# A change to a kernel

A Trainium2 kernel in raw Bass. Each change is traced through the code before it is run; then its result is given, and at the end why.

## The inputs

From the reference program:

~~~python
D_MODEL = 1024
BATCH = 1
SEQ = 512
DEPTH = 2
DEC_BATCH = 8
DEC_SEQ = 4
PAST_LEN = 2048
PAGE_SIZE = 128
F32 = jnp.float32
BRANCH_WIDTH = D_MODEL // 2
N_BRANCH = 4
A_HEAD_DIM = 64
A_HEADS = BRANCH_WIDTH // A_HEAD_DIM
A_KV_HEADS = A_HEADS // 2
IDX_HEADS = 8
IDX_DIM = 64
TOPK_MAX = 256
Q_BLOCK = 128
R_HEADS = 4
R_DK = BRANCH_WIDTH // R_HEADS
R_DV = BRANCH_WIDTH // R_HEADS
R_CHUNK = 128
ROPE_BASE = 10000.0
H_HEADS = 4
H_DK = 128
H_DV = BRANCH_WIDTH // H_HEADS
H_CHUNK = 64
MIN_FORGET = 1e-30
M_HEAD_DIM = 64
M_HEADS = BRANCH_WIDTH // M_HEAD_DIM
M_INNER = M_HEADS * M_HEAD_DIM
M_GROUPS = 2
M_STATE = 128
M_CONV = 4
M_CHUNK = 128
M_CONV_DIM = M_INNER + 2 * M_GROUPS * M_STATE
D_FF = -(-8 * D_MODEL // (3 * 256)) * 256
RMS_EPS = 1e-6
GN_EPS = 1e-6
MASK_VALUE = -1e30
SPLIT_POINTS = tuple(sum(SPLIT_SIZES[:i + 1]) for i in range(len(SPLIT_SIZES) - 1))
D_IN = sum(SPLIT_SIZES)
kernel_name = 'hybrid_dsa_retnet_hgrn2_mamba2_step'
~~~

The reference program's inputs, by name, type and shape:

~~~text
x_prompt: float32 [1, 512, 1024]
x_sample: float32 [8, 4, 1024]
cache_k: float32 [2, 160, 128, 4, 64]
cache_v: float32 [2, 160, 128, 4, 64]
cache_kidx: float32 [2, 160, 128, 64]
state_ret: float32 [2, 8, 4, 128, 128]
state_hgrn: float32 [2, 8, 4, 128, 128]
state_ssm: float32 [2, 8, 8, 64, 128]
state_conv: float32 [2, 8, 3, 1024]
page_table: int32 [8, 16]
norm1_g: float32 [2, 1024]
w_in: float32 [2, 1024, 11344]
q_norm_g: float32 [2, 64]
k_norm_g: float32 [2, 64]
lb_param: float32 [2, 512]
hgrn_norm_g: float32 [2, 128]
A_log: float32 [2, 8]
dt_bias: float32 [2, 8]
D_skip: float32 [2, 8]
conv_w: float32 [2, 4, 1024]
conv_b: float32 [2, 1024]
ssm_norm_g: float32 [2, 512]
w_branch: float32 [2, 4, 512, 1024]
w_out: float32 [2, 1024, 1024]
norm2_g: float32 [2, 1024]
w_gu: float32 [2, 1024, 5632]
w_down: float32 [2, 2816, 1024]
~~~

## The kernel

This version passes the check below. Parts that the changes do not touch are left out, as marked.

~~~python
from contextlib import ExitStack
import numpy as np
import concourse.bass as bass
from concourse import mybir
ALU = mybir.AluOpType
ACT = mybir.ActivationFunctionType
F32 = mybir.dt.float32
I32 = mybir.dt.int32
AX = mybir.AxisListType.X
P = 128
DM = 1024
SEQ = 512
DEPTH = 2
NB = 8
TS = 4
NS = NB * TS
# ... lines 17 to 35 left out
for _n, _w in (("ident", 128), ("ones", 128), ("after", 128), ("tri", 128), ("lv_sum", 7 * 128), ("tri_s", 32), ("after_s", 32),
               ("seqhot", 8), ("qmask", 256), ("lv_mask", 6 * 32), ("lns", 1), ("rdec", 4 * 128), ("rq", 4), ("rk", 4), ("rdec_s", 4 * 32), ("rq_s", 4),
               ("rk_s", 4), ("cos", 5 * 64), ("sin", 5 * 64), ("neg", 128), ("neg_s", 32), ("eps", 1),
               ("rep", 2 * 128), ("wsel", 2 * NS), ("hsel", 8), ("sum4", NS), ("block", 1), ("rk_ht", 1)):
# ... lines 40 to 43 left out
def constants():
# ... lines 45 to 59 left out
    put("seqhot", (t[:, None] // TS) == np.arange(NB)[None])
# ... lines 61 to 107 left out
    put("hsel", (r[:, None] // TS) % 8 == np.arange(8)[None])
# ... lines 109 to 115 left out
def trunk(nc, inp, out):
    es = ExitStack()
    with es:
        sems, stage_sems, stage_stack, group = {}, {}, [None], [None]
        group_sems = {}
        def S(name):
            if name in LAYER_SEMS:
                if name not in sems:
                    sems[name] = es.enter_context(nc.semaphore(name))
                return sems[name]
            if group[0] is not None:
                own, lent = group_sems[group[0]], group_sems.get({"d": "a", "f": "b"}.get(group[0]), {})
                if name not in own:
                    own[name] = list(lent.values())[len(own)] if len(own) < len(lent) else es.enter_context(nc.semaphore(name))
                return own[name]
            if name not in stage_sems:
                stage_sems[name] = stage_stack[0].enter_context(nc.semaphore(name))
            return stage_sems[name]
# ... lines 134 to 180 left out
        def bc(ap, axis, n):
            u = ap.unsqueeze(axis)
            shape = list(u.shape)
            shape[axis] = n
            return u.broadcast_to(shape)
# ... lines 186 to 200 left out
        ps = [es.enter_context(nc.psum_tensor(f"ps{i}", [P, 512], F32)) for i in range(8)]
# ... lines 202 to 205 left out
        def K(name):
            return cst[:, C[name][0]:C[name][0] + C[name][1]]
        ident, ones, tri, after = K("ident"), K("ones"), K("tri"), K("after")
        eps = K("eps")
# ... lines 210 to 257 left out
        J = {name: i for i, (name, _, _) in enumerate(jobs)}
# ... lines 259 to 262 left out
        def stream(sp, upto, l):
            for j in range(issued[0], min(upto, len(jobs))):
# ... lines 265 to 278 left out
                elif name[:2] == "wo":
                    src = inp["w_out"][lay].rearrange("o (c p) n -> p (o c) n", p=P)[:, :, at * 512:at * 512 + 512]
                    sp.dma_start(dst, src).then_inc(S(f"weights_in{j % 2}"), 16)
                elif name[:2] == "gu":
# ... lines 283 to 286 left out
                elif name[:2] == "dn":
# ... lines 288 to 291 left out
                elif name == "ikiw":
# ... lines 293 to 367 left out
        def take_act(act, k):
# ... lines 369 to 379 left out
            elif name == "akv" and in_strips(k):
# ... lines 381 to 383 left out
            elif name == "aq":
                ins = act.activation(keep_at["qn"][0:m, at, :], bank[0:m, :], ACT.Copy)
            elif name == "akv":
                act.activation(keep_at["kn"][0:m, at, :], bank[0:m, 0:256], ACT.Copy)
                ins = act.activation(keep_at["vn"][0:m, at, :], bank[0:m, 256:512], ACT.Copy)
            elif name == "iq":
                ins = act.activation(keep_at["iqT"][:, at // P, t], bank[:, 0:HALF], ACT.Copy)
            elif name == "ikiw":
# ... lines 392 to 395 left out
            elif name[:4] == "gate":
# ... lines 397 to 406 left out
            else:
# ... lines 408 to 415 left out
                elif name == "c0":
# ... lines 417 to 479 left out
        def take_to(who, eng, upto):
            for k in range(done[who], upto):
                if who == "act" and table[k][0][:4] == "gate" and table[k][5] == "act":
                    last = [i for i in range(k) if table[i][5] == "dve" and
                            table[i][0][3:] == table[k][0][5:]]
                    if last:
                        eng.wait_ge(S("taken_dve"), taken_by(last[-1])[1])
# ... lines 487 to 493 left out
        class Share:
            def __init__(self, last, weights):
                self.a = {w: starts_at[0] for w in ("pe", "act", "dve")}
                self.a0, self.b = starts_at[0], starts[END[last]]
                self.cum = np.cumsum(weights) / np.sum(weights)
                self.p = {"pe": 0, "act": 0, "dve": 0}
                self.last = last
# ... lines 501 to 505 left out
            def end(self, who, eng):
                assert self.p[who] in (0, len(self.cum)) or who == "dve", (who, self.p[who], len(self.cum))
                finish_to(who, eng, self.last)
        starts_at = [0]
        def prologue():
            ar = Arena(arena, 0, AN)
            xnat = ar.take(5, DM)
            with nc.Block() as block:
# ... lines 514 to 536 left out
                def _(act):
# ... lines 538 to 542 left out
                    act.activation(lbt[:, :], lbt[:, :], ACT.Exp).then_inc(S("lb_exp"), 1)
                @block.vector
                def _(dve):
# ... lines 546 to 549 left out
                    vch.link(dve, dve.tensor_scalar(rows_at[:, :], rows_at[:, :], 32.0, K("block"), ALU.mult, ALU.add))
# ... lines 551 to 585 left out
        def rms_act(act, nth):
# ... lines 587 to 590 left out
            act.activation(rstd, rstd, ACT.Exp, scale=-0.5).then_inc(S(f"rstd_ready{nth}"), 1)
# ... lines 592 to 607 left out
        def stage_a(l):
# ... lines 609 to 655 left out
            with Part("a_turn", "a", 1) as a_turn:
                @a_turn.vector
                def _(dve):
                    for a, nh, ss, g, sem in ((qn, 8, ssq, gq, "q"), (kn, 4, ssk, gk, "k")):
# ... lines 660 to 664 left out
                        vch.link(dve, dve.tensor_tensor(a2, a2, bc(ss, 2, 64), ALU.mult))
                        dve.tensor_tensor(a2, a2, bc(g, 1, 5 * nh), ALU.mult).then_inc(S(sem + "_normed"), 1)
# ... lines 667 to 671 left out
                def _(act):
                    for i, ss in enumerate((ssq, ssk)):
                        act.wait_ge(S("qk_sq"), i + 1)
                        ach.link(act, act.activation(ss, ss, ACT.Ln, bias=eps, scale=1.0 / 64))
                        act.activation(ss, ss, ACT.Exp, scale=-0.5).then_inc(S("qk_rstd"), 1)
# ... lines 677 to 689 left out
                def _(pe):
# ... lines 691 to 694 left out
                    for g in range(10):
# ... lines 696 to 705 left out
                        for i, (t0, m) in enumerate(tiles):
                            if g < 4:
                                src = qn[0:m, i, g * P:g * P + P]
                            elif g < 8:
# ... lines 710 to 740 left out
            with Part("a_attend", "a", 2) as a_attend:
# ... lines 742 to 745 left out
                def _(pe):
                    share.point("pe", pe)
                    a_attend.enter("pe", pe)
                    for i in range(NT):
                        L = (i + 1) * P
                        q0 = i * P
                        for hp in range(4):
                            if hp >= 2:
                                pe.wait_ge(S("idx_relu"), 8 * i + 2 * hp - 2)
                            elif i:
# ... lines 756 to 798 left out
                def _(act):
                    share.point("act", act)
                    for i in range(NT):
# ... lines 802 to 811 left out
                        def probs(h):
# ... lines 813 to 816 left out
                            act.activation(Pr[:, n % 2, 0:L], St[:, n % 2, 0:L], ACT.Exp, bias=mx[:, n % 2, 0:1],
# ... lines 818 to 838 left out
                def _(dve):
                    for i in range(NT):
# ... lines 841 to 850 left out
                        vch.link(dve, dve.tensor_tensor(score[:, L - P:L], score[:, L - P:L], K("neg"), ALU.add))
                        topk(dve, score[:, 0:L], work[:, 0:L], bias[:, 0:L], m8, TOPK_P if L > TOPK_P else L)
                        vch.link(dve, dve.tensor_tensor(bias[:, L - P:L], bias[:, L - P:L], K("neg"), ALU.add))
# ... lines 854 to 879 left out
        def stage_a_sample(l, idx_at, keep, vn, kTs, iwn, qT, ikT, iqT):
# ... lines 881 to 914 left out
            with Part("a_sample", "a", 3, ("pe", "pool")) as a_sample:
# ... lines 916 to 919 left out
                def _(pool):
# ... lines 921 to 938 left out
                    for q in range(1, 64):
                        if 6 <= q < 38:
                            pool.wait_ge(S("k_turned"), 2 * (q - 6) + 2)
                        elif q >= 38:
# ... lines 943 to 950 left out
                def _(pe):
                    share.point("pe", pe)
                    a_sample.enter("pe", pe)
                    for g in range(2):
                        mm = pe.matmul(ps[4][:, g * 8:g * 8 + 8], K("rep")[0:NS, g * P:g * P + P], iwn[0:NS, 4, :])
# ... lines 956 to 1027 left out
                    for u in range(10):
# ... lines 1029 to 1032 left out
                        pe.matmul(ps[4 + u % 2][:, 0:w], K("rep")[0:NS, g * P:g * P + P], score[0:NS, c * 512:c * 512 + w]).then_inc(S("bias_spread"), 1)
# ... lines 1034 to 1064 left out
                    for b in range(NB):
                        for j in range(2):
                            mm = pe.matmul(ps[0][:, j * 256 + b * 32:j * 256 + b * 32 + 32], Os[:, b, j * P:j * P + P], K("sum4"))
# ... lines 1068 to 1070 left out
                def _(act):
# ... lines 1072 to 1103 left out
                    for g in range(2):
                        act.wait_ge(S("smax_ready"), g + 1)
                        act.activation(St[:, g, :], St[:, g, :], ACT.Exp, bias=mx[:, g:g + 1], accum_out=sm[:, g:g + 1]).then_inc(S("sexp_ready"), 1)
# ... lines 1107 to 1126 left out
                def _(dve):
# ... lines 1128 to 1134 left out
                    for g in range(2):
                        vch.link(dve, dve.tensor_tensor(w8[:, g, :], ps[4][:, g * 8:g * 8 + 8], K("hsel"), ALU.mult))
                        vch.link(dve, dve.tensor_reduce(wcol[:, g:g + 1], w8[:, g, :], AX, ALU.add))
                        ins = dve.tensor_scalar(WS[:, g, :], K("wsel")[:, g * NS:g * NS + NS], wcol[:, g:g + 1], None, ALU.mult)
# ... lines 1139 to 1154 left out
                    vch.link(dve, dve.tensor_tensor(score[0:NS, PAST:LK], score[0:NS, PAST:LK], K("neg_s")[0:NS], ALU.add))
                    topk(dve, score[0:NS], score[0:NS], score[0:NS], m8, TOPK_S)
                    dve.tensor_tensor(score[0:NS, PAST:LK], score[0:NS, PAST:LK], K("neg_s")[0:NS], ALU.add).then_inc(S("bias_ready"), 1)
# ... lines 1158 to 1179 left out
        def stage_retention(l):
# ... lines 1181 to 1199 left out
            with Part("retention", "b", 4) as retention:
                @retention.tensor
                def _(pe):
# ... lines 1203 to 1212 left out
                    for i, (t0, m) in enumerate(tiles):
                        last = i == 4
# ... lines 1215 to 1223 left out
                        if not last:
# ... lines 1225 to 1247 left out
                        if not last:
# ... lines 1249 to 1263 left out
                        if not last:
# ... lines 1265 to 1267 left out
                def _(act):
# ... lines 1269 to 1276 left out
                    for i, (t0, m) in enumerate(tiles):
# ... lines 1278 to 1285 left out
                        act.activation(r, r, ACT.Exp, scale=-0.5).then_inc(S("b_rstd"), 1)
# ... lines 1287 to 1292 left out
                def _(dve):
                    hv = lambda a, m: a[0:m, :].rearrange("p (h d) -> p h d", h=4)
                    L = vch.link
                    def rotate(i):
                        m = tiles[i][1]
                        last = i == 4
                        dve.wait_ge(S(f"b_tile_in{i % 2}"), 16 * (i // 2 + 1))
                        cs = bc(K("cos").rearrange("p (t f) -> p t f", t=5)[0:m, i, :], 1, 4)
                        sn = bc(K("sin").rearrange("p (t f) -> p t f", t=5)[0:m, i, :], 1, 4)
# ... lines 1302 to 1311 left out
                        L(dve, dve.tensor_tensor(hv(qr, m), hv(qr, m), bc(K("rq_s" if last else "rq")[0:m], 2, P), ALU.mult))
                        dve.tensor_tensor(hv(kd[i % 2], m), hv(kr, m), bc(K("rk_s" if last else "rk")[0:m], 2, P), ALU.mult).then_inc(S("b_qk_ready"), 1)
                    share.point("dve", dve)
                    rotate(0)
                    for i, (t0, m) in enumerate(tiles):
                        last = i == 4
                        share.point("dve", dve)
                        dve.wait_ge(S("b_scores"), i + 1)
                        dve.tensor_tensor(A[0:m, 0:4 * m], ps[2][0:m, 0:4 * m], K("rdec_s" if last else "rdec")[0:m], ALU.mult).then_inc(S("b_weights"), 1)
                        share.point("dve", dve)
                        if last:
                            dve.wait_ge(S("b_turn_taken"), i + 1)
                            msk = K("qmask").rearrange("p (b t) -> p b t", b=NB)
                            dve.tensor_tensor(qm.rearrange("p b (h t) -> p b h t", h=4), bc(qT[:, 0:P].rearrange("p (h t) -> p h t", h=4), 1, NB),
                                              bc(msk, 2, 4), ALU.mult).then_inc(S("b_q_masked"), 1)
                            dve.wait_ge(S("b_rows_in"), 16 * 8)
                            dve.tensor_tensor(Vx, bc(v_ht, 1, NB), bc(K("hsel"), 2, P), ALU.mult).then_inc(S("b_v_spread"), 1)
                            dve.wait_ge(S("b_k_turned"), 1)
                            dve.tensor_scalar(kds, ps[4][:, 0:P], K("rk_ht"), None, ALU.mult).then_inc(S("b_kd"), 1)
# ... lines 1331 to 1344 left out
                        nh = 1 if last else 4
# ... lines 1346 to 1351 left out
                        L(dve, dve.tensor_tensor(y, o, bc(mean, 2, P), ALU.subtract))
# ... lines 1353 to 1356 left out
                        L(dve, dve.tensor_tensor(y, y, bc(sq, 2, P), ALU.mult))
                        dve.tensor_tensor(t2[:, 0:nh * P], t2[:, 0:nh * P], g_ht if last else g(i), ALU.mult).then_inc(S("b_y"), 1)
                        share.point("dve", dve)
                        if last:
# ... lines 1361 to 1399 left out
        def stage_hgrn(l):
# ... lines 1401 to 1422 left out
            dec = Es[:, 384:416].rearrange("p (h b) -> p b h", h=4)
# ... lines 1424 to 1432 left out
            lvz = K("lv_sum").rearrange("p (l t) -> p l t", l=7)
            mask = K("lv_mask").rearrange("p (s n) -> p s n", s=6)
            share = Share("wb11", [5] + [3, 3, 4, 4, 4, 3] * 4 + [3, 3, 4, 4, 4])
            with Part("hgrn", "c", 5) as hgrn:
                @hgrn.gpsimd
                def _(pool):
                    pool.memset(A, 0.0).then_inc(S("c_A_zero"), 1)
                    for i in range(4):
# ... lines 1441 to 1443 left out
                        pool.tensor_tensor(g4, g4, bc(ghg, 1, 4), ALU.mult).then_inc(S("c_gain"), 1)
# ... lines 1445 to 1449 left out
                    for half in range(2):
                        for h in range(4):
                            s0 = S0[:, half * 4:half * 4 + 4, h, :]
                            pool.tensor_tensor(s0, s0, bc(dec[:, half * 4:half * 4 + 4, h], 2, P), ALU.mult).then_inc(S("c_state_decayed"), 1)
                @hgrn.tensor
                def _(pe):
# ... lines 1456 to 1509 left out
                    def start_rows():
# ... lines 1511 to 1514 left out
                        for h in range(4):
                            mm = pe.matmul(ps[5][h * NS:h * NS + NS, 0:P], K("after_s")[0:NS], sf(4)[0:NS, h * P:h * P + P])
                        mm.then_inc(S("c_aft"), 1)
                        for h in range(4):
                            w = sf(4)[0:NS, h * P:h * P + P]
                            pe.matmul(ps[0][:, h * 96:h * 96 + 32], w, K("tri_s")[0:NS])
                            pe.matmul(ps[0][:, h * 96 + 32:h * 96 + 96].rearrange("p (s t) -> p s t", s=2), w, lvz[0:NS, 0:2, 0:NS])
                            mm = pe.matmul(ps[0][:, 384 + h * NB:384 + h * NB + NB], w, K("seqhot")[0:NS])
# ... lines 1523 to 1587 left out
                def _(act):
# ... lines 1589 to 1593 left out
                    def take_start(i):
# ... lines 1595 to 1601 left out
                        act.activation(kd[i % 2], ps[5][:, :], ACT.Exp).then_inc(S("c_kexp"), 1)
                    def decays(i, h):
# ... lines 1604 to 1607 left out
                        for half in range(2):
                            act.wait_ge(S("c_z"), 2 * (4 * i + h) + half + 1)
                            act.activation(E[hp][:, h % 2, 4 * half:4 * half + 4].rearrange("p s t -> p (s t)"), ps[(0, 5)[half]][:, :], ACT.Exp).then_inc(S("c_e"), 1)
# ... lines 1611 to 1619 left out
                    for i in range(4):
# ... lines 1621 to 1631 left out
                        else:
# ... lines 1633 to 1636 left out
                            act.activation(kds, ps[5][:, 0:P], ACT.Exp).then_inc(S("c_kexp"), 1)
                            act.wait_ge(S("c_z"), 33)
                            act.wait_ge(S("c_x"), 8)
                            act.activation(Es, ps[0][:, 0:416], ACT.Exp).then_inc(S("c_es"), 1)
# ... lines 1641 to 1649 left out
                        act.activation(sm[:, 1, :], sm[:, 1, :], ACT.Exp, scale=-0.5, bias=K("lns")).then_inc(S("c_rstd"), 1)
# ... lines 1651 to 1663 left out
                    act.activation(sm[:, 1, 0:1], sm[:, 1, 0:1], ACT.Exp, scale=-0.5, bias=K("lns")).then_inc(S("c_rstd"), 1)
# ... lines 1665 to 1671 left out
                def _(dve):
# ... lines 1673 to 1720 left out
                    for i in range(4):
# ... lines 1722 to 1731 left out
                        dve.tensor_tensor(Dm[:, 0:4], ps[1][:, :].rearrange("p (s h n) -> p s h n", s=4, h=4), bc(mask[:, 0:4], 2, 4), ALU.mult)
                        L(dve, dve.tensor_tensor(Dm[:, 4:6], ps[2][:, 0:256].rearrange("p (s h n) -> p s h n", s=2, h=4), bc(mask[:, 4:6], 2, 4), ALU.mult))
# ... lines 1734 to 1784 left out
                    msk = K("qmask").rearrange("p (b t) -> p b t", b=NB)
                    dve.tensor_tensor(qm.rearrange("p b (h t) -> p b h t", h=4), bc(QDs, 1, NB), bc(msk, 2, 4), ALU.mult).then_inc(S("c_q_masked"), 1)
# ... lines 1787 to 1789 left out
                    L(dve, dve.tensor_tensor(Dm[0:NS, 0:3], ps[1][0:NS, 0:384].rearrange("p (s h n) -> p s h n", s=3, h=4), bc(mask[0:NS, 0:3], 2, 4), ALU.mult))
                    dve.wait_ge(S("c_out"), 4)
                    dve.tensor_reduce(As[0:NS], Dm[0:NS, 0:3].rearrange("p s h n -> p h n s"), AX, ALU.add).then_inc(S("c_A"), 1)
                    dve.tensor_tensor(Vx, bc(v_ht, 1, NB), bc(K("hsel"), 2, P), ALU.mult).then_inc(S("c_v_spread"), 1)
# ... lines 1794 to 1808 left out
                def _(sp):
                    last = J["wb11"]
                    for i in range(1, 4):
# ... lines 1812 to 1819 left out
                        if i >= 2:
                            stream(sp, last + i - 2, l)
# ... lines 1822 to 1827 left out
                    stream(sp, last + 1, l)
                    sp.wait_ge(S("c_sp"), 4)
                    sp.dma_start(out["hgrn_prompt"][lay].rearrange("o b h d e -> d (o b h) e"), Sp).then_inc(S("hgrn_stored"), 16)
                    stream(sp, last + 3, l)
        def stage_ssm(l):
# ... lines 1833 to 1849 left out
            with Part("conv", "d", 6) as conv:
# ... lines 1851 to 1854 left out
                def _(dve):
# ... lines 1856 to 1861 left out
                    L(dve, dve.tensor_tensor(ut, dt, bc(dtb, 1, 5), ALU.add))
# ... lines 1863 to 1866 left out
                    dve.scalar_tensor_tensor(a, dt, -1.0, bc(ea, 1, 5), ALU.mult, ALU.mult).then_inc(S("a_ready"), 1)
# ... lines 1868 to 1882 left out
                def _(act):
# ... lines 1884 to 1890 left out
                    act.activation(ea, alog, ACT.Exp)
                    ach.link(act, act.activation(au, au, ACT.Exp, scale=-1.0))
# ... lines 1893 to 1898 left out
                        act.activation(xc[:, c, SEQ:T], accs[:, c % 2, :], ACT.Silu).then_inc(S("conv_taken"), 1)
                        share_c.point("act", act)
                    share_c.end("act", act)
                    act.wait_ge(S("conv_state_turned"), 1)
                    for half in range(2):
                        act.activation(cp[0:3, half * 512:half * 512 + 512], ps[half][0:3, :], ACT.Copy)
                        ins = act.activation(cs[0:24, half * 512:half * 512 + 512], ps[2 + half][0:24, :], ACT.Copy)
                    ins.then_inc(S("conv_state_ready"), 1)
                @conv.tensor
                def _(pe):
                    share_c.point("pe", pe)
                    conv.enter("pe", pe)
                    pe.wait_ge(S("conv_in"), 16)
                    for c in range(8):
                        mm = pe.transpose(ps[4][:, c * 24:c * 24 + 24], cst_in[0:24, c * P:c * P + P], ident[0:24, 0:24])
                    mm.then_inc(S("conv_in_turned"), 1)
                    for c in range(8):
                        share_c.point("pe", pe)
                    share_c.end("pe", pe)
                    pe.wait_ge(S("conv_in_taken"), 1)
                    pe.wait_ge(S("a_ready"), 1)
                    for i in range(4):
                        for n, w in enumerate((tri, after, ones)):
                            pe.matmul(ps[4][:, 256 + i * 24 + n * 8:256 + i * 24 + n * 8 + 8], w, a[:, i, :])
                    for n, w in enumerate((K("tri_s"), K("after_s"))):
                        pe.matmul(ps[4][0:NS, 352 + n * 8:352 + n * 8 + 8], w[0:NS], a[0:NS, 4, :])
                    pe.wait_ge(S("tail_ready"), 1)
                    pe.wait_ge(S("d_in"), 16 * 3)
                    for c in range(8):
                        at = c % 4 * P
                        pe.transpose(ps[c // 4][0:3, at:at + P], raw[:, c, SEQ:SEQ + 3], ident)
                        mm = pe.transpose(ps[2 + c // 4][0:24, at:at + P], tail[:, c, :], ident)
                    mm.then_inc(S("conv_state_turned"), 1)
                @conv.sync
                def _(sp):
                    for w in range(4):
                        sp.wait_ge(S(f"spilled{w}"), spilled_by("xbc1", w))
                    sp.dma_start(xT[:, 0:4, :], saved_x[:, 0:4, :]).then_inc(S("x_left_back"), 16)
                    sp.dma_start(cst_in[0:24, :], inp["state_conv"][lay].rearrange("o b j n -> (o b j) n")).then_inc(S("conv_in"), 16)
                    sp.dma_start(xs_in, spill_x[:, SEQ:T].rearrange("(c p) t -> p c t", p=P)).then_inc(S("d_in"), 16)
                    sp.wait_ge(S("d_padded"), 1)
                    for half in range(2):
                        sp.dma_start(raw[:, half * 4:half * 4 + 4, 3:SEQ + 3],
                                     spill_x[half * 512:half * 512 + 512, 0:SEQ].rearrange("(c p) t -> p c t", p=P)).then_inc(S("d_in"), 16)
                    S0 = arena[:, 2 * 4 * 512:2 * 4 * 512 + NB * 4 * P].rearrange("p (b h e) -> p (b h) e", b=NB, h=4)
                    sp.dma_start(out["hgrn_sample"][lay].rearrange("o b h d e -> d (o b h) e"), S0).then_inc(S("hgrn_stored"), 16)
                    stream(sp, J["wb21"] + 1, l)
                    sp.wait_ge(S("conv_state_ready"), 1)
                    sp.dma_start(out["conv_prompt"][lay].rearrange("o b j n -> (o b j) n"), cp[0:3, :]).then_inc(S("conv_stored"), 16)
                    sp.dma_start(out["conv_sample"][lay].rearrange("o b j n -> (o b j) n"), cs[0:24, :]).then_inc(S("conv_stored"), 16)
            ar = Arena(arena, keep, ANB)
            z = ar.take(2, 512)
            h0 = Arena(brT_, 0, 8 * T).take(NB, 4, P)
            AW, W = ar.take(8 * P), ar.take(8 * P)
            xn2, xw, hp, y = ar.take(2, 512), ar.take(512), ar.take(512), ar.take(512)
            t_x = AW[:, 512:1024]
            Bn2 = ar.take(2, 256)
            ecs = ar.take(5, 3, 8)
            wt = ar.take(8)
            ss = ar.take(2)
            dec = ar.take(4, NB)
            t = xw
            hs = (W[:, 0:512], AW[:, 0:512])
            CM = W[:, 512:1024].rearrange("p (g b t) -> p g b t", g=2, b=NB)
            Bx = AW.rearrange("p (b s) -> p b s", b=NB)
            qt = xn2[:, 1, 0:258]
            xw_qt = xn2[:, 1, 384:512]
            added = (0, 1, 4, 3)
            def load_state(sp):
                for b in range(0, NB, 2):
                    sp.dma_start(h0[:, b:b + 2].rearrange("p b q s -> p (b q) s"),
                                 inp["state_ssm"][lay, b:b + 2].rearrange("o b (q x) p s -> (x p) (o b q) s", x=2)).then_inc(S("ssm_in"), 16)
            share = Share("gate31", [5, 2] + [2, 2, 2, 2, 1] * 5)
            job0 = J["gate31"] - 1
            with Part("scan", "d", 7) as scan:
                @scan.gpsimd
# ... lines 1975 to 1982 stand in the diff
                @scan.sync
                def _(sp):
                    for i, (t0, m) in enumerate(tiles):
                        if i >= 2:
                            sp.wait_ge(S("d_y"), i - 1)
                        sp.dma_start(z[0:m, i % 2, :], spill[8, t0:t0 + m, :]).then_inc(S(f"z_in{i % 2}"), 16)
                        if i == 1:
                            load_state(sp)
                        if i >= 2:
                            stream(sp, min(job0 + i - 1, job0 + 2), l)
                    stream(sp, job0 + 4, l)
                    sp.wait_ge(S("ssm_new"), 8)
                    sp.dma_start(out["ssm_sample"][lay].rearrange("o b (q x) p s -> (x p) (o b q) s", x=2), h0.rearrange("p b q s -> p (b q) s")).then_inc(S("ssm_stored"), 16)
                    sp.wait_ge(S("ssm_prompt_ready"), 1)
                    sp.dma_start(out["ssm_prompt"][lay].rearrange("o b (q x) p s -> (x p) (o b q) s", x=2), hp.rearrange("p (q s) -> p q s", q=4)).then_inc(S("ssm_stored"), 16)
                    stream(sp, J["wo0"] + 1, l)
                    sp.wait_ge(S("taken_dve"), taken_by(END["wb31"] - 1)[1])
                    sp.dma_start(xT[:, 4:8, :], saved_x[:, 4:8, :]).then_inc(S("x_back"), 16)
                    stream(sp, J["wo1"] + 1, l)
                    sp.wait_ge(S("ssm_stored"), 32)
                @scan.tensor
                def _(pe):
                    def front(i):
                        t0, m = tiles[i]
                        for c in range(4):
                            pe.transpose(ps[0][0:m, c * P:c * P + P], xc[:, c, t0:t0 + m], ident)
                        for c in range(2):
                            pe.transpose(ps[1][0:m, c * P:c * P + P], xc[:, 4 + c, t0:t0 + m], ident)
                        for c in range(2):
                            mm = pe.matmul(ps[1][0:m, 256 + c * m:256 + c * m + m], xc[:, 4 + c, t0:t0 + m], xc[:, 6 + c, t0:t0 + m])
                        mm.then_inc(S("d_turned"), 1)
                    share.point("pe", pe)
                    scan.enter("pe", pe)
                    front(0)
                    share.point("pe", pe)
                    for i, (t0, m) in enumerate(tiles):
                        Bn = Bn2[:, i % 2]
                        last = i == 4
                        triu, aft = (K("tri_s")[0:NS], K("after_s")[0:NS]) if last else (tri, after)
                        if last:
                            pe.wait_ge(S("ssm_prompt_ready"), 1)
                        if i == 0:
                            pe.wait_ge(S("d_decays"), 1)
                        pe.wait_ge(S("d_segs"), i + 1)
                        for h in range(8):
                            mm = pe.matmul(ps[3 + h // 4][0:m, h % 4 * m:h % 4 * m + m], AW[0:m, h * m:h * m + m], triu)
                        mm.then_inc(S("d_seg_sums"), 1)
                        share.point("pe", pe)
                        share.point("pe", pe)
                        pe.wait_ge(S("d_weights"), i + 1)
                        if i >= 1:
                            pe.wait_ge(S("d_y_taken"), i)
                        for h in range(8):
                            mm = pe.matmul(ps[5][0:m, h * 64:h * 64 + 64], W[0:m, h * m:h * m + m], t_x[0:m, h * 64:h * 64 + 64])
                        if not last:
                            for gg in range(2):
                                if i > 0:
                                    pe.matmul(ps[3][0:m, gg * 256:gg * 256 + 256], xc[:, 6 + gg, t0:t0 + m], hp[:, gg * 256:gg * 256 + 256])
                                mm = pe.matmul(ps[4][:, gg * 256:gg * 256 + 256], Bn[0:m, gg * P:gg * P + P], xw[0:m, gg * 256:gg * 256 + 256])
                            mm.then_inc(S("d_out"), 1)
                            front(i + 1)
                        else:
                            mm.then_inc(S("d_out"), 1)
                            for q in range(4):
                                r = slice(q * NS, q * NS + NS)
                                pe.matmul(ps[0][r, 0:P], xc[:, q, SEQ:T], ident)
                                pe.matmul(ps[0][r, P:2 * P], xc[:, 4 + q // 2, SEQ:T], ident)
                                mm = pe.matmul(ps[0][r, 2 * P:2 * P + 2], ident[0:NS, 0:NS], wt[0:NS, 2 * q:2 * q + 2])
                            mm.then_inc(S("d_rows"), 1)
                            pe.wait_ge(S("ssm_in"), 64)
                            def turn_state(b):
                                if b >= 2:
                                    pe.wait_ge(S("hs_taken"), b - 1)
                                for qq in range(4):
# ... lines 2057 to 2062 stand in the diff
                                    turn_state(b + 1)
                                pe.wait_ge(S("hs_taken"), b + 1)
                                for gg in range(2):
# ... lines 2066 to 2075 stand in the diff
                        for c in range(4):
                            mm = pe.transpose(ps[5][:, c * m:c * m + m], y[0:m, c * P:c * P + P], ident[0:m, 0:m])
                        mm.then_inc(S("d_y_turned"), 1)
                        if last:
                            pe.wait_ge(S("b_spread"), 1)
                            pe.wait_ge(S("ssm_decays"), 1)
                            for half in range(2):
                                for q in range(4):
                                    if half:
                                        pe.wait_ge(S("ssm_new"), q + 1)
                                    r = slice(q * NS, q * NS + NS)
                                    pe.matmul(ps[added[q]][:, :], xw_qt[r], Bx[r, half * 4:half * 4 + 4, :].rearrange("p b s -> p (b s)")).then_inc(S("ssm_add"), 1)
                                if half == 0:
                                    share.point("pe", pe)
                        else:
                            share.point("pe", pe)
                        if i == 3:
                            for qq in range(4):
                                mm = pe.transpose(ps[4][:, qq * P:qq * P + P], hp[:, qq * P:qq * P + P], ident)
                            mm.then_inc(S("hp_turned"), 1)
                    share.end("pe", pe)
                    pe.wait_ge(S("d_y_taken"), 5)
                    finish_to("pe", pe, "wb31")
                @scan.scalar
                def _(act):
                    def take_front(i):
                        m = tiles[i][1]
                        act.wait_ge(S("d_turned"), i + 1)
                        act.activation(xn2[0:m, i % 2, :], ps[0][0:m, :], ACT.Copy)
                        act.activation(Bn2[0:m, i % 2, :], ps[1][0:m, 0:256], ACT.Copy).then_inc(S("d_taken"), 1)
                    act.preload_act_table_set(LN_EXP)
                    act.activation(ecs[:, 0:4].rearrange("p i k h -> p (i k h)"), ps[4][:, 256:352], ACT.Exp)
                    act.activation(ecs[0:NS, 4, 0:2].rearrange("p k h -> p (k h)"), ps[4][0:NS, 352:368], ACT.Exp).then_inc(S("d_decays"), 1)
                    share.point("act", act)
                    take_front(0)
                    share.point("act", act)
                    for i, (t0, m) in enumerate(tiles):
                        last = i == 4
                        act.wait_ge(S("d_seg_sums"), i + 1)
                        for half in range(2):
                            ins = act.activation(W[0:m, half * 4 * m:half * 4 * m + 4 * m], ps[3 + half][0:m, 0:4 * m], ACT.Exp)
                        ins.then_inc(S("d_seg_exp"), 1)
                        share.point("act", act)
                        share.point("act", act)
                        if last:
                            act.wait_ge(S("d_out"), 5)
                            act.wait_ge(S("d_rows"), 1)
                            act.activation(qt, ps[0][:, 0:258], ACT.Copy).then_inc(S("d_rows_taken"), 1)
                            for b in range(NB):
                                act.wait_ge(S("hs_turned"), b + 1)
# ... lines 2126 to 2133 stand in the diff
                        act.wait_ge(S("d_sq"), i + 1)
                        ach.link(act, act.activation(ss[0:m, :], ss[0:m, :], ACT.Ln, bias=eps[0:m], scale=1.0 / 256))
                        act.activation(ss[0:m, :], ss[0:m, :], ACT.Exp, scale=-0.5).then_inc(S("d_rstd"), 1)
                        share.point("act", act)
                        act.wait_ge(S("d_y_turned"), i + 1)
                        if i == 0:
                            act.wait_ge(S("conv_stored"), 32)
                        act.activation(brT[:, 12:16, t0:t0 + m], ps[5][:, 0:4 * m].rearrange("p (c t) -> p c t", c=4), ACT.Copy).then_inc(S("d_y_taken"), 1)
                        share.point("act", act)
                        if i == 3:
                            act.wait_ge(S("hp_turned"), 1)
                            act.activation(hp[:, :], ps[4][:, :], ACT.Copy).then_inc(S("ssm_prompt_ready"), 1)
                    share.end("act", act)
                    finish_to("act", act, "wb31")
                @scan.vector
                def _(dve):
                    L = vch.link
                    def v3(x, m, k):
                        return x[0:m].rearrange("p (k d) -> p k d", k=k)
                    def segments(i):
                        m = tiles[i][1]
                        aft = K("after_s")[0:NS] if i == 4 else after
                        dve.tensor_tensor(AW[0:m, 0:8 * m].rearrange("p (h n) -> p h n", h=8), bc(aft, 1, 8), bc(a[0:m, i, :], 2, m), ALU.mult).then_inc(S("d_segs"), 1)
                    share.point("dve", dve)
                    segments(0)
                    share.point("dve", dve)
                    for i, (t0, m) in enumerate(tiles):
                        last = i == 4
                        triu = K("tri_s")[0:NS] if last else tri
                        xn, Bn, ec = xn2[:, i % 2], Bn2[:, i % 2], ecs[:, i]
                        dve.wait_ge(S("d_taken"), i + 1)
                        cbm = ps[1][0:m, 256:256 + 2 * m].rearrange("p (g n) -> p g n", g=2)
                        L(dve, dve.tensor_tensor(v3(y, m, 1)[:, 0, 0:2 * m].rearrange("p (g n) -> p g n", g=2), cbm, bc(triu, 1, 2), ALU.mult))
                        L(dve, dve.tensor_tensor(wt[0:m, :], ec[0:m, 1, :], dt[0:m, i, :], ALU.mult))
                        L(dve, dve.tensor_tensor(v3(xw, m, 8), v3(xn, m, 8), bc(wt[0:m, :], 2, 64), ALU.mult))
                        dve.wait_ge(S("d_seg_exp"), i + 1)
                        L(dve, dve.tensor_tensor(v3(t_x, m, 8), v3(xn, m, 8), bc(dt[0:m, i, :], 2, 64), ALU.mult))
                        dve.tensor_tensor(W[0:m, 0:8 * m].rearrange("p (g h n) -> p g h n", g=2, h=4), W[0:m, 0:8 * m].rearrange("p (g h n) -> p g h n", g=2, h=4),
# ... lines 2172 to 2211 stand in the diff
                                for q in range(4):
                                    n = 4 * half + q
                                    dve.wait_ge(S("ssm_add"), n + 1)
                                    dve.wait_ge(S("ssm_decayed"), n + 1)
                                    st = h0[:, half * 4:half * 4 + 4, q, :]
                                    dve.tensor_tensor(st, st, ps[added[q]][:, :].rearrange("p (b s) -> p b s", b=4), ALU.add).then_inc(S("ssm_new"), 1)
                                if half == 0:
                                    share.point("dve", dve)
                        else:
                            share.point("dve", dve)
                    share.end("dve", dve)
                    finish_to("dve", dve, "wb31")
        def stage_ff(l):
            ff = Arena(arena, 0, AN - 4 * T).take(FC, T)
            ff_end = FC * T
            rest = Arena(arena, ff_end, AN - 4 * T)
            br = Arena(brT_, T, 16 * T)
            t_gu = br.take(3, 4, HALF)
            s_wo = Arena(brT_, T, 16 * T).take(2, 3, 4, P)
            t_wo = Arena(brT_, 7 * T, 16 * T).take(3, 4, HALF)
            t_dn = [br.take(3, 6, HALF), Arena(hT_, 0, KC * T).take(3, 5, HALF)]
            s_gu = [Arena(arena, ff_end, AN - 4 * T).take(3, 4, P), Arena(stage, 0, 4 * 512).take(3, 4, P)]
            s_first = Arena(brT_, 13 * T, 16 * T).take(3, 4, P)
            s_dn = [rest.take(3, 6, P), Arena(brT_, T, 16 * T).take(3, 6, P)]
            part_of = [[sg[:, u + 2 * b, h * HALF:h * HALF + HALF] for u in range(2) for h in range(2)] for b in range(2)]
            lo, hi = slice(0, HALF), slice(HALF, T)
            gu, dn, n_all = 4, 26, 34
            seven = (1, 6, 2, 7, 5, 3, 4)
            event = {1: 0, 6: 1, 2: 2, 7: 3, 5: 4, 3: 5, 4: 6}
            order, free, bank_of, freed_by = {}, [(0, 0)] * 8, {}, {}
            behind_sums, sums_banks = {}, set()
            def place(n, p):
                order[n, p] = len(order) + 1
                early = n < gu or (n < gu + 2 and p < 3)
                b = min(range(2 if early else 0, 8), key=lambda i: free[i])
                bank_of[n, p], freed_by[n, p] = b, free[b]
                behind_sums[n, p] = b < 2 and b not in sums_banks
                if b < 2:
                    sums_banks.add(b)
                free[b] = (6 * n + event[p], n + 1 if p == 1 else 0)
            for first, count in ((0, 4), (gu, 22), (dn, 4), (dn + 4, 4)):
                u = 0
                if first == gu:
                    free[0] = free[1] = (6 * gu - 1, 0)
                if first <= dn:
                    for n, p in [(0, 1), (1, 1), (0, 2), (1, 2)] + [(n, p) for n in range(2) for p in (6, 7, 5, 3, 4)]:
                        place(first + n, p)
                    u = 2
                for n in range(first + u, first + count):
                    for p in seven:
                        place(n, p)
            ff_order[0] = order
            def bank(n, p):
                return ps[bank_of[n, p]][:, lo]
            def kn(n):
                return 4 if n < dn else 6 if n < dn + 4 else 5
            def job_of(n):
                return J[f"wo{n // 2}" if n < gu else f"gu{(n - gu) // 2}" if n < dn else f"dn{n - dn}"]
            def weights(n):
                k = kn(n)
                if n < dn:
                    w = slot3(job_of(n))
                    a, b = (n % 2 * 256, n % 2 * 256 + P) if n < gu else (n % 2 * P, 256 + n % 2 * P)
                else:
                    w = slot[job_of(n) % 2].rearrange("p (c n) -> p c n", n=256)
                    a, b = 0, P
                return w[:, 0:k, a:a + P], w[:, k:2 * k, a:a + P], w[:, 0:k, b:b + P], w[:, k:2 * k, b:b + P]
            def sums(n):
                if n == gu:
                    return s_first
                if n < dn:
                    return s_wo[:, n % 2] if n < gu else s_gu[n % 2]
                return s_dn[n % 2][:, :, 0:kn(n), :]
            def right(n):
                k = kn(n)
                src, c, t = (mg, 0, t_wo) if n < gu else (hT, 0, t_gu) if n < dn else (ff, 0, t_dn[0]) if n < dn + 4 else (ff, 12, t_dn[1])
                return (src[:, c:c + k, lo], src[:, c:c + k, hi], src[:, c + k:c + 2 * k, lo], src[:, c + k:c + 2 * k, hi],
# ... lines 2289 to 2291 left out
            with Part("ff", "f", 8) as ff_part:
# ... lines 2293 to 2296 left out
                def _(pe):
                    ff_part.enter("pe", pe)
                    for n, p in order:
# ... lines 2300 to 2327 left out
                        elif taken:
# ... lines 2329 to 2333 left out
                def _(act):
                    def copy_p1(n):
                        if gu + 2 <= n < dn + 2:
                            act.wait_ge(S("pair_done"), n - 1 - gu)
                        elif n >= 2:
# ... lines 2339 to 2356 left out
                    for n in range(gu, n_all):
# ... lines 2358 to 2360 left out
                        elif n not in (gu, gu + 1, dn + 1):
# ... lines 2362 to 2388 left out
                def _(dve):
# ... lines 2390 to 2403 left out
                    def right_sums(n, step):
# ... lines 2405 to 2410 left out
                        elif step == 1:
                            vch.link(dve, dve.tensor_tensor(t2, r22, t1, ALU.subtract))
                        elif step == 2:
# ... lines 2414 to 2614 left out
~~~

## The check

Each version is built for the chip and then run in the instruction-level simulator with its race detector on. The run must end, and the outputs must be finite and agree with the reference within bounds. A version can fail by a data race, a semaphore race, a deadlock, NaN or inf, wrong values, a read of memory that it has not written, or a refusal by the build. The simulator fills memory that was never written with NaN and refuses most reads of bytes that still belong to an earlier tile.

## Change 1, to the kernel above

~~~diff
--- before.py
+++ after.py
@@ -1975,8 +1975,8 @@
                 def _(pool):
                     pool.wait_ge(S("ssm_in"), 64)
                     pool.wait_ge(S("ssm_decays"), 1)
-                    pool.wait_ge(S("hs_turned"), 8)
                     for half in range(2):
+                        pool.wait_ge(S("hs_turned"), 4 * half + 4)
                         for q in range(4):
                             st = h0[:, half * 4:half * 4 + 4, q, :]
                             pool.tensor_tensor(st, st, bc(dec[:, q, half * 4:half * 4 + 4], 2, P), ALU.mult).then_inc(S("ssm_decayed"), 1)
@@ -2057,6 +2057,10 @@
                                     mm = pe.transpose(ps[1 + b % 2 * 3][:, qq * P:qq * P + P], h0[:, b, qq, :], ident)
                                 mm.then_inc(S("hs_turned"), 1)
                             turn_state(0)
+                            pe.wait_ge(S("a_spread"), 1)
+                            for qq in range(4):
+                                mm = pe.matmul(ps[0][:, 384 + qq * NB:384 + qq * NB + NB], y[0:NS, qq * P:qq * P + P], K("seqhot")[0:NS])
+                            mm.then_inc(S("ssm_decay_sums"), 1)
                             pe.wait_ge(S("c_masked"), 1)
                             for b in range(NB):
                                 if b < NB - 1:
@@ -2066,10 +2070,6 @@
                                     mm = pe.matmul(ps[3][0:NS, gg * 256:gg * 256 + 256], CM[:, gg, b, :], hs[b % 2][:, gg * 256:gg * 256 + 256],
                                                    start=(b == 0 and gg == 0), stop=(b == NB - 1 and gg == 1), skip_group_check=True)
                                 mm.then_inc(S("hs_used"), 1)
-                            pe.wait_ge(S("a_spread"), 1)
-                            for qq in range(4):
-                                mm = pe.matmul(ps[1][:, qq * NB:qq * NB + NB], y[0:NS, qq * P:qq * P + P], K("seqhot")[0:NS])
-                            mm.then_inc(S("ssm_decay_sums"), 1)
                         share.point("pe", pe)
                         share.point("pe", pe)
                         pe.wait_ge(S("d_y"), i + 1)
@@ -2126,8 +2126,9 @@
                                 if b >= 2:
                                     act.wait_ge(S("hs_used"), b - 1)
                                 act.activation(hs[b % 2][:, :], ps[1 + b % 2 * 3][:, :], ACT.Copy).then_inc(S("hs_taken"), 1)
-                            act.wait_ge(S("ssm_decay_sums"), 1)
-                            act.activation(dec.rearrange("p q b -> p (q b)"), ps[1][:, 0:32], ACT.Exp).then_inc(S("ssm_decays"), 1)
+                                if b == 1:
+                                    act.wait_ge(S("ssm_decay_sums"), 1)
+                                    act.activation(dec.rearrange("p q b -> p (q b)"), ps[0][:, 384:416], ACT.Exp).then_inc(S("ssm_decays"), 1)
                         else:
                             take_front(i + 1)
                         share.point("act", act)
@@ -2172,40 +2173,43 @@
                                           bc(y[0:m, 0:2 * m].rearrange("p (g n) -> p g n", g=2), 2, 4), ALU.mult).then_inc(S("d_weights"), 1)
                         share.point("dve", dve)
                         share.point("dve", dve)
-                        dve.wait_ge(S("d_out"), i + 1)
                         if last:
                             msk = K("qmask").rearrange("p (b t) -> p b t", b=NB)
+                            dve.wait_ge(S("d_out"), 5)
                             dve.tensor_copy(v3(y, NS, 8), bc(a[0:NS, 4, :], 2, 64)).then_inc(S("a_spread"), 1)
                             for gg in range(2):
                                 ins = dve.tensor_tensor(CM[:, gg], bc(xc[:, 6 + gg, SEQ:T], 1, NB), msk, ALU.mult)
                             ins.then_inc(S("c_masked"), 1)
                             dve.wait_ge(S("d_rows_taken"), 1)
                             dve.tensor_tensor(xw_qt.rearrange("p (x d) -> p x d", x=2), qt[:, 0:P].rearrange("p (x d) -> p x d", x=2), bc(qt[:, 2 * P:2 * P + 2], 2, 64), ALU.mult)
-                            dve.wait_ge(S("ssm_decays"), 1)
-                            dve.wait_ge(S("hs_used"), 8)
-                            dve.tensor_tensor(Bx, bc(qt[:, P:2 * P], 1, NB), bc(K("hsel"), 2, P), ALU.mult).then_inc(S("b_spread"), 1)
                         else:
-                            if i == 0:
-                                L(dve, dve.tensor_copy(hp[:, :], ps[4][:, :]))
-                            else:
-                                L(dve, dve.tensor_tensor(v3(hp, P, 8), v3(hp, P, 8), bc(ec[:, 2, :], 2, 64), ALU.mult))
-                                L(dve, dve.tensor_tensor(hp[:, :], hp[:, :], ps[4][:, :], ALU.add))
+                            dve.wait_ge(S("d_out"), i + 1)
                         dve.wait_ge(S(f"z_in{i % 2}"), 16 * (i // 2 + 1))
                         L(dve, dve.tensor_tensor(v3(t, m, 8), v3(xn, m, 8), bc(dskip[0:m, :], 2, 64), ALU.mult))
                         L(dve, dve.tensor_tensor(t[0:m, :], t[0:m, :], ps[5][0:m, :], ALU.add))
+                        if last:
+                            dve.wait_ge(S("hs_used"), 8)
+                            dve.wait_ge(S("ssm_decay_sums"), 1)
                         if i > 0:
                             L(dve, dve.tensor_tensor(v3(y, m, 8), ps[3][0:m, :].rearrange("p (k d) -> p k d", k=8), bc(ec[0:m, 0, :], 2, 64), ALU.mult))
                             L(dve, dve.tensor_tensor(t[0:m, :], t[0:m, :], y[0:m, :], ALU.add))
                         L(dve, dve.tensor_tensor(y[0:m, :], t[0:m, :], z[0:m, i % 2, :], ALU.mult))
                         L(dve, dve.tensor_tensor(t[0:m, :], y[0:m, :], y[0:m, :], ALU.mult))
                         dve.tensor_reduce(ss[0:m, :], v3(t, m, 2), AX, ALU.add).then_inc(S("d_sq"), 1)
-                        if not last:
-                            segments(i + 1)
+                        if last:
+                            dve.tensor_tensor(Bx, bc(qt[:, P:2 * P], 1, NB), bc(K("hsel"), 2, P), ALU.mult).then_inc(S("b_spread"), 1)
+                        elif i == 0:
+                            L(dve, dve.tensor_copy(hp[:, :], ps[4][:, :]))
+                        else:
+                            L(dve, dve.tensor_tensor(v3(hp, P, 8), v3(hp, P, 8), bc(ec[:, 2, :], 2, 64), ALU.mult))
+                            L(dve, dve.tensor_tensor(hp[:, :], hp[:, :], ps[4][:, :], ALU.add))
                         share.point("dve", dve)
                         share.point("dve", dve)
                         dve.wait_ge(S("d_rstd"), i + 1)
                         L(dve, dve.tensor_tensor(v3(y, m, 2), v3(y, m, 2), bc(ss[0:m, :], 2, 256), ALU.mult))
                         dve.tensor_tensor(y[0:m, :], y[0:m, :], gssm[0:m, :], ALU.mult).then_inc(S("d_y"), 1)
+                        if not last:
+                            segments(i + 1)
                         dve.wait_ge(S("d_y_turned"), i + 1)
                         if last:
                             for half in range(2):
~~~

### Trace

1. The hunks in order.
 - Pool: `hs_turned >= 8` becomes `4 * half + 4` inside the half loop. It guards `h0[:, half*4:half*4+4]`.
 - PE, first hunk: the `a_spread` wait and four `seqhot` matmuls now stand after `turn_state(0)`. They target `ps[0][:, 384:416]` and increment `ssm_decay_sums`.
 - PE, second hunk: the old copy, after the `hs_used` loop and into `ps[1][:, 0:32]`, goes, with its wait.
 - ACT: the `dec` exponential moves inside the b loop at b == 1 and reads `ps[0][:, 384:416]`.
 - DVE: the `d_out` wait is split. The `ssm_decays` wait goes and a `ssm_decay_sums` wait arrives. The `hs_used >= 8` wait moves later. `Bx` is written after `d_sq`, the `hp` update moves after `d_sq`, and `segments(i + 1)` moves after `d_y`.

2. Pool. For half 0, `hs_turned >= 4` means b = 0..3 have been transposed, and the pool writes `h0[:, 0:4]`. PE may still read b = 4..7, which are other bytes. For half 1 the value 8 covers the rest. `ssm_in >= 64` covers the four loads of 16 each. `dec` is ready through `ssm_decays`. This closes with the two thresholds.

3. Can the earlier `dec` chain deadlock? At i = 4 PE does `d_rows`, `turn_state(0)` (hs_turned = 1), waits `a_spread`, does the sums, waits `c_masked`, then does `turn_state(1)`. DVE gives `a_spread` and `c_masked` after `d_out >= 5`, which PE has already posted. ACT takes b = 0, takes b = 1 (hs_turned = 2, with no `hs_used` wait), then waits `ssm_decay_sums`, which was issued before `turn_state(1)`. PE at b = 0 needs only `hs_taken >= 1`. For b = 2 ACT needs `hs_used >= 1`, and PE gets there without `ssm_decays`. There is no cycle.

4. Operands of the moved matmuls. `y[0:NS]` holds the spread `a` from DVE, behind `a_spread`. The output is 4 × 8 = 32 fp32 columns, 384 to 415, inside the 512-column bank 0, on all 128 partitions. ACT reads the same 32 columns. The shapes agree.

5. Who else uses bank 0 at that time? PE has just written `ps[0][r, 0:P]`, `ps[0][r, P:2 * P]` and `ps[0][r, 2 * P:2 * P + 2]` for q = 0..3, so columns 0..257 on partitions 0..127, and posted `d_rows`. ACT then runs `act.activation(qt, ps[0][:, 0:258], ACT.Copy).then_inc(S("d_rows_taken"), 1)`. So ACT reads bank 0 in all four quadrants.
 The question is whether PE's new write to bank 0 waits for that read. PE's waits between `d_rows` and the new matmuls are `ssm_in >= 64` (loads queued in tile 1), `hs_taken` only for b >= 2, which does not apply to `turn_state(0)`, and `a_spread >= 1`.

6. Does `a_spread` carry the ACT read indirectly? DVE waits `d_out >= 5`, copies into `y` and increments `a_spread`; only afterwards, past the CM products, does it wait `d_rows_taken`. `d_out` = 5 is posted by PE before the row matmuls. So `a_spread` can be 1 before ACT has begun its copy. `c_masked` stands after the new matmuls and also precedes the `d_rows_taken` wait. The ACT read and the PE write are therefore unordered.

7. Do the disjoint columns save it? Columns 0..257 and 384..415 share no bytes, so no value is overwritten. The Trainium skill's PSUM page says the hazard goes by bank and 32-partition quadrant, not by address: a TensorE write against a ScalarE read of disjoint columns of one bank collides, without arbitration. In time the two also sit close: after `d_rows` PE has only four transposes into `ps[1]` before the sums, while ACT streams 258 columns plus its fixed cost. In the old code the sums lay in bank 1, after `hs_used` had reached 8 and so after ACT's last hs copy, and bank 0 was next written after `ssm_decays`, which followed `d_rows_taken` on ACT. The removed placement carried that order.

8. The remaining ACT read `ps[0][:, 384:416]` waits `ssm_decay_sums`; PE's next write of bank 0, `ps[added[0]]`, waits `ssm_decays`. That one is ordered.

9. DVE, last tile. `t` gets `xn * dskip + ps[5]` after `d_out >= 5`; PE's next `ps[5]` write, the y transposes, waits `d_y`. `ps[3]` is read after `hs_used >= 8`. The next overwrite of `y` follows `ssm_decay_sums`, so PE has finished reading the spread `a`. `Bx` covers all of `AW`, including `hs[1]` and `t_x`; `hs_used >= 8` and `d_out >= 5` precede it. `qt` was waited through `d_rows_taken`. These hold.

10. `hp` moved later, tiles 0 to 3. It reads `ps[4]`, written by PE before `d_out`. The next write of `ps[4]` is the segment sums of tile i + 1, which wait `d_segs >= i + 2`, posted by `segments(i + 1)`, now after the `hp` update and after `d_rstd`. For i = 3 the `hp` transposes into `ps[4]` come after PE's `d_y >= 4`. PE's read of `hp` in tile i + 1 waits `d_weights`, which is later still. `t` aliases `xw`, but PE read `xw` before `d_out`.

11. `segments(i + 1)` after `d_y`: PE's tile i work needs `d_y` but no later `d_segs`, and ACT needs `d_y_turned`. DVE posts `d_segs` before it waits `d_y_turned`. No cycle shows; the left-out body of `share.point` is not judged.

12. Weighing. The waits elsewhere close. The one open place is bank 0 at the last tile: PE's decay-sum write against ACT's `qt` copy, with no semaphore between them and the same quadrants. It is met first, before any wrong value could reach an output. The doubt is whether the detector reports disjoint columns of one bank. The forecast is a data race by PSUM bank conflict.

Verdict before the run: it fails with a data race (chance of passing: 19 in 100).

### Result

The version failed with a data race.

~~~text
PsumBankConflict: PSUM bank conflict (core 0): Activation READ(ps0) and the earlier PE WRITE(ps0) both use PSUM bank 0, partitions 0-31, and nothing orders them: the earlier instruction is PE instruction #3644 and engine Activation is only synchronized with PE instructions through #3636.
Prior Instruction I-4640 :  PE Matmult out=[dt.float32@ps0_set+408:[[512, 128], [1, 8]]] in=[dt.float32@cst_set+1472:[[3748, 32], [1, 8]], dt.float32@arena_set+9896:[[17840, 32], [1, 128]]] start_tensor_calc=True stop_tensor_calc=True tile_size=(32, 128) tile_position=(0, 0)  update:S[kidx_in21]++1
Current Instruction I-7753 : ACT Activation wait:S[kidx_turned]>=1 out=[dt.float32@arena_set+7976:[[17840, 128], [1, 258]]] in=[dt.float32@ps0_set:[[512, 128], [1, 258]], 0, 1, 0] func=ActivationFunctionType.Copy  update:S[page_in4]++1
~~~

## Trying a fix

Steps 5 to 7 found this. PE #3644 is the qq = 3 decay-sum matmul (columns 408 to 415); Activation reads the 258 `qt` columns of bank 0, synchronized only through #3636. A repair can put `d_rows_taken` before the sums, keeping their early place.

~~~diff
--- before.py
+++ after.py
@@ -2059,4 +2059,5 @@
                             turn_state(0)
                             pe.wait_ge(S("a_spread"), 1)
+                            pe.wait_ge(S("d_rows_taken"), 1)
                             for qq in range(4):
                                 mm = pe.matmul(ps[0][:, 384 + qq * NB:384 + qq * NB + NB], y[0:NS, qq * P:qq * P + P], K("seqhot")[0:NS])
~~~

The increment of `d_rows_taken` sits on the `qt` copy itself, so all four sum matmuls now follow that read. ACT needs only `d_out` and `d_rows` for the copy, both posted earlier by PE, so no cycle arises, and DVE's own wait at 1 is unaffected. The later exponential still waits `ssm_decay_sums`. The remaining risk is a hidden race in the moved DVE lines, or the changed first-use order of lent semaphores; both look small. Chance of passing: 87 in 100.

The patched version passed the check.

The run confirms that one wait for `d_rows_taken`, after `a_spread`, cures the fault, and that its order makes no cycle; it was not run on a chip. The wait stands directly before the sums. PE works in program order, so it also holds `turn_state(1)`, which writes `ps[4]` and does not need it, until ACT's copy is done. DVE could instead wait `d_rows_taken` before its `a_spread` copy, but that would also hold back `c_masked`.

## Why change 1 failed

The rule that decides the case is in the message and in the Trainium skill's PSUM page: two engines must be ordered by bank and quadrant, not by address. Before the change the sums lay in `ps[1]`, behind the `hs_used` loop, so they shared no bank with ACT's `qt` copy.

A chip would be harmed if the two overlap in time: that page reports the collision error and wrong reads even for disjoint columns.

The trace in hindsight. The forecast was right. Steps 5 to 7 decided it, and they hold. The result settles the doubt in step 12, since the checker does report disjoint columns of one bank. The next writes of bank 0 named in steps 7 and 8 leave out whatever the unseen body of `share.point` issues. The order in step 9 was not tested by this failure; the pass of the patched version, which keeps those DVE lines and the `ssm_decay_sums` wait, agrees with it.

To carry over. When an access is moved into a PSUM bank and quadrant that another engine also reads or writes, find the wait that orders the two. Disjoint columns do not make them safe, while different quadrants do. A semaphore from a third engine helps only if its increment follows the earlier access.
